# A change to a kernel

A Trainium2 kernel in Tile. Each change is traced through the code before it is run; then its result is given, and at the end why.

## The inputs

From the reference program:

~~~python
D_MODEL = 1024
BATCH = 1
SEQ = 512
DEPTH = 1
N_META = 16
CHUNK = 128
PAD_FRONT = CHUNK - N_META
D_MIX = D_MODEL
RET_HEADS = 4
RET_DK = D_MIX // 2 // RET_HEADS
RET_DV = D_MIX // 2 // RET_HEADS
MLSTM_HEADS = 4
MLSTM_DH = D_MIX // 2 // MLSTM_HEADS
CONV_K = 5
N_EXPERTS = 16
EC_CAPACITY = 2
D_FF = 128 * ((8 * D_MODEL // 3 + 127) // 128)
ROPE_BASE = 10000.0
EPS = 1e-6
NEG = -1e30
RET_QK = RET_HEADS * RET_DK
RET_V = RET_HEADS * RET_DV
ML_W = MLSTM_HEADS * MLSTM_DH
N_GATES = 4 * MLSTM_HEADS
PROJ_SIZES = (RET_QK, RET_QK, RET_V, RET_V, ML_W, ML_W, ML_W, ML_W, N_GATES)
PROJ_COLS = sum(PROJ_SIZES)
SPLIT_AT = tuple(int(s) for s in np.cumsum(PROJ_SIZES)[:-1])
kernel_name = 'hybrid_retention_mlstm_ec_block'
_drawn_inputs = setup_inputs
def setup_inputs(seed: int = 0) -> dict:
    key = jax.random.key(seed)
    ks = jax.random.split(key, 17)
    f32 = jnp.float32
    nrm = jax.random.normal
    x = nrm(ks[0], (BATCH, SEQ, D_MODEL), f32)
    meta_tokens = nrm(ks[1], (N_META, D_MODEL), f32)
    mix_norm_g = 1.0 + 0.05 * nrm(ks[2], (DEPTH, D_MODEL), f32)
    w_in = nrm(ks[3], (DEPTH, D_MODEL, PROJ_COLS), f32) * (D_MODEL ** -0.5)
    f_bias = jnp.tile(jnp.linspace(3.0, 6.0, MLSTM_HEADS, dtype=f32), 2)
    base_gates = jnp.concatenate([jnp.zeros((2 * MLSTM_HEADS,), f32), f_bias])
    b_gates = base_gates[None, :] + 0.1 * nrm(ks[4], (DEPTH, N_GATES), f32)
    conv_w = nrm(ks[5], (DEPTH, CONV_K, 2 * ML_W), f32) * (CONV_K ** -0.5)
    conv_b = 0.01 * nrm(ks[6], (DEPTH, 2 * ML_W), f32)
    scales = 5.0 + jnp.arange(RET_HEADS, dtype=f32)
    gamma_logit = jnp.log(2.0 ** scales - 1.0)
    ret_decay_logit = gamma_logit[None, None, :] + 0.05 * nrm(ks[7], (DEPTH, 2, RET_HEADS), f32)
    ret_gn_g = 1.0 + 0.05 * nrm(ks[8], (DEPTH, RET_V), f32)
    mlstm_gn_g = 1.0 + 0.05 * nrm(ks[9], (DEPTH, ML_W), f32)
    w_out = nrm(ks[10], (DEPTH, D_MIX, D_MODEL), f32) * (D_MIX ** -0.5)
    ffn_norm_g = 1.0 + 0.05 * nrm(ks[11], (DEPTH, D_MODEL), f32)
    w_router = nrm(ks[12], (DEPTH, D_MODEL, N_EXPERTS), f32) * (D_MODEL ** -0.5)
    w_gate = nrm(ks[13], (DEPTH, N_EXPERTS, D_MODEL, D_FF), f32) * (D_MODEL ** -0.5)
    w_up = nrm(ks[14], (DEPTH, N_EXPERTS, D_MODEL, D_FF), f32) * (D_MODEL ** -0.5)
    w_down = nrm(ks[15], (DEPTH, N_EXPERTS, D_FF, D_MODEL), f32) * (D_FF ** -0.5)
    final_norm_g = 1.0 + 0.05 * nrm(ks[16], (D_MODEL,), f32)
    return {'x': x, 'meta_tokens': meta_tokens, 'mix_norm_g': mix_norm_g, 'w_in': w_in,
            'b_gates': b_gates, 'conv_w': conv_w, 'conv_b': conv_b,
            'ret_decay_logit': ret_decay_logit, 'ret_gn_g': ret_gn_g, 'mlstm_gn_g': mlstm_gn_g,
            'w_out': w_out, 'ffn_norm_g': ffn_norm_g, 'w_router': w_router, 'w_gate': w_gate,
            'w_up': w_up, 'w_down': w_down, 'final_norm_g': final_norm_g}
def setup_inputs(seed=0):
    import zlib
    import numpy as np
    out = dict(_drawn_inputs(seed))
    spreads = {}
    factors = {'conv_b': 6.93, 'ret_gn_g': 2.959, 'mlstm_gn_g': 2.676, 'ffn_norm_g': 3.454}
    for name, (base, spread) in spreads.items():
        noise = np.random.default_rng([zlib.crc32(name.encode()), seed]).standard_normal(out[name].shape)
        drawn = base * np.exp(spread * noise) if base else spread * noise
        out[name] = jnp.asarray(drawn.astype(out[name].dtype))
    for name, factor in factors.items():
        out[name] = (out[name] * factor).astype(out[name].dtype)
    return out
~~~

## The kernel

This version passes the check below. Parts that the changes do not touch are left out, as marked.

~~~python
from contextlib import ExitStack
import concourse.bass as bass
import concourse.tile as tile
from concourse import mybir
from concourse._compat import with_exitstack
F32 = mybir.dt.float32
F32R = mybir.dt.float32r
I32 = mybir.dt.int32
U32 = mybir.dt.uint32
AF = mybir.ActivationFunctionType
ALU = mybir.AluOpType
AX = mybir.AxisListType
PSUM = bass.MemoryType.PSUM
DRAM = bass.MemoryType.DRAM
N = 528
NMETA = 16
D = 1024
KT = 8
H = 4
DH = 128
F = 2816
FT = 22
E = 16
CAP = 66
EPS = 1e-6
HALVES = ((0, 256), (256, 272))
TILES = ((0, 128), (128, 128), (256, 16), (272, 128), (400, 128))
OFF = 400
TW = 928
SLABS = 10
RB = 6
RT = 88
@with_exitstack
def block_kernel(ctx: ExitStack, tc: tile.TileContext, a, out):
    nc = tc.nc
    P = 128
    def bcast(ap, n, offset=0):
        return bass.AP(tensor=ap.tensor, offset=ap.offset + offset, ap=[[0, P], [1, n]])
    keep = ctx.enter_context(tc.tile_pool(name="keep", bufs=1))
    dram = ctx.enter_context(tc.tile_pool(name="scratch", bufs=1, space=DRAM))
    u_rows = dram.tile([N, D], F32, name="u_rows")
    h_rows = dram.tile([N, D], F32, name="h_rows")
    ident = keep.tile([P, P], F32, name="ident")
    nc.sync.dma_start(ident, a["ident"])
    eps_t = keep.tile([P, 1], F32, name="eps_t")
    nc.vector.memset(eps_t, EPS)
    idx_t = keep.tile([P, E], I32, name="idx_t")
    val_t = keep.tile([P, E], F32, name="val_t")
# ... lines 49 to 87 stand in the diff
    nc.vector.memset(pick[:, P - 1:P].bitcast(F32), 1.0)
    mhalf = cst.tile([P, 6], F32, name="mhalf")
    nc.gpsimd.memset(mhalf, -0.5)
    w2 = []
    for i in range(2):
        t2h = cst.tile([P, 272], F32R, name=f"w2h{i}")
        t2l = cst.tile([P, 272], F32R, name=f"w2l{i}")
        nc.gpsimd.memset(t2h.bitcast(F32), 0.0)
        nc.gpsimd.memset(t2l.bitcast(F32), 0.0)
        w2.append((t2h, t2l))
    w2n = [0]
    gbias = cst.tile([P, 1], F32, name="gbias")
    wg_raw = gk.tile([P, KT, 4, H], F32, name="wg_raw")
    nc.sync.dma_start(wg_raw.rearrange("p k g h -> p (k g h)"), a["w_in_g"])
    for g in range(4):
        nc.sync.dma_start(gbias[32 * g:32 * g + H], a["b_gates"][g * H:(g + 1) * H])
    conv_w = cst.tile([P, KT, 5], F32, name="conv_w")
    conv_b = cst.tile([P, KT], F32, name="conv_b")
    gn = cst.tile([P, KT], F32, name="gn")
    center = cst.tile([P, P], F32, name="center")
    center_r = cst.tile([P, P], F32R, name="center_r")
    lg = cst.tile([P, 2 * H], F32, name="lg")
    rstd = cst.tile([P, N], F32, name="rstd")
    ssq = cst.tile([P, 5], F32, name="ssq")
    nc.vector.memset(ssq, 1.0)
    rcol = cst.tile([P, 5], F32, name="rcol")
    for i in range(5):
        n = min(P, N - i * P)
        hr = gk.tile([P, D], F32, name="hrow", bufs=2)
# ... lines 117 to 123 stand in the diff
    nc.sync.dma_start(center, a["center"])
    nc.vector.tensor_copy(center_r, center)
    wg_h = gk.tile([P, KT, P], F32R, name="wg_h")
    wg_l = gk.tile([P, KT, P], F32R, name="wg_l")
    nc.gpsimd.memset(wg_h.bitcast(F32), 0.0)
    nc.gpsimd.memset(wg_l.bitcast(F32), 0.0)
    wgh4 = wg_h.rearrange("p k (g c) -> p k g c", g=4)[:, :, :, :H]
    wgl4 = wg_l.rearrange("p k (g c) -> p k g c", g=4)[:, :, :, :H]
    for g in range(4):
        nc.vector.tensor_copy(wgh4[:, :, g], wg_raw[:, :, g])
        nc.vector.tensor_sub(wgl4[:, :, g], wg_raw[:, :, g], wgh4[:, :, g])
    def project(ps, i, h, l):
        l0, ln = HALVES[i]
        for k in range(KT):
            wh = h[:, k * P:(k + 1) * P]
            wl = l[:, k * P:(k + 1) * P]
# ... lines 140 to 151 stand in the diff
    for i in range(4):
        nc.tensor.transpose(pt[:, i * P:(i + 1) * P], rcol[:, i:i + 1].to_broadcast([P, P]), ident)
    nc.vector.tensor_copy(rstd[:, :512], pt)
    pt = psum("acc")
    nc.tensor.transpose(pt[:, :16], rcol[:16, 4:5].to_broadcast([16, P]), ident[:16, :16])
    nc.vector.tensor_copy(rstd[:, 512:], pt[:, :16])
    for i, (l0, ln) in enumerate(HALVES):
        nc.vector.tensor_mul(pre[:, l0:l0 + ln], gps[i][:, :ln], rstd[:, l0:l0 + ln])
# ... lines 160 to 206 stand in the diff
        for t in range(len(TILES)):
            t0 = TILES[t][0]
# ... lines 209 to 257 stand in the diff
                t0 = TILES[t][0]
                o = ps[:, (t - lo) * DH:(t - lo + 1) * DH]
                if mat is ident:
                    nc.tensor.transpose(o, vT[:, t0:t0 + P], ident)
                else:
                    nc.tensor.matmul(o, vT[:, t0:t0 + P], mat, start=True, stop=True)
# ... lines 264 to 276 stand in the diff
                                    op0=ALU.mult, op1=ALU.add)
            for j in range(1, 5):
                nc.vector.scalar_tensor_tensor(acc, xq[:, j:j + N], conv_w[:, c, j:j + 1], acc,
                                               op0=ALU.mult, op1=ALU.add)
# ... lines 281 to 300 stand in the diff
                sl = slice(l0, l0 + ln)
                nc.vector.tensor_mul(t1[:, sl], ps[i][:, :ln], cosr[:, sl])
# ... lines 303 to 321 stand in the diff
            wl = wk.tile([P, 272], F32R, name="wt_l", bufs=3)
        else:
            wh, wl = w2[w2n[0] % 2]
            w2n[0] += 1
        tn = TILES[i][1]
        nc.scalar.activation(wh[:tn, :ln], wf[:tn, :ln], AF.Copy)
        nc.vector.tensor_sub(wl[:tn, :ln], wf[:tn, :ln], wh[:tn, :ln])
        return wh, wl
    def scores(p, i, l0, ln):
        s = psum("s")
        ks = slice(TILES[i][0], TILES[i][0] + P)
        (qh, ql), (kh, kl) = p["q"], p["k"]
        nc.tensor.matmul(s[:, :ln], kh[:, ks], qh[:, l0:l0 + ln], start=True, stop=False)
        nc.tensor.matmul(s[:, :ln], kh[:, ks], ql[:, l0:l0 + ln], start=False, stop=False)
        nc.tensor.matmul(s[:, :ln], kl[:, ks], qh[:, l0:l0 + ln], start=False, stop=True)
        return s
    def weigh(ps, p, i, w, ln, start, stop):
        vh, vl = p["v"]
        nc.tensor.matmul(ps[:, :ln], vh[:, i], w[0][:, :ln], start=start, stop=False)
        nc.tensor.matmul(ps[:, :ln], vl[:, i], w[0][:, :ln], start=False, stop=False)
        nc.tensor.matmul(ps[:, :ln], vh[:, i], w[1][:, :ln], start=False, stop=stop)
# ... lines 343 to 349 stand in the diff
            den = psum("acc")
            use = [[i for i, (t0, tn) in enumerate(TILES) if (t0 < l0 + ln if d == 0 else t0 + tn > l0)]
                   for d in range(2)]
            todo = [(i, d) for i in range(len(TILES)) for d in range(2) if i in use[d]]
            for i, (t0, tn) in enumerate(TILES):
                s = scores(p, i, l0, ln)
                for d in range(2):
                    if i not in use[d]:
                        continue
# ... lines 359 to 365 stand in the diff
                        nc.gpsimd.affine_select(ev, ev, pattern=[[sg, ln]], base=sg * (l0 - t0),
                                                channel_multiplier=-sg, compare_op=ALU.is_ge, fill=0.0)
                    nc.vector.tensor_mul(ev, s[:tn, :ln], ev)
                    w = weights_split(e, i, ln)
                    weigh(ps[d], p, i, w, ln, i == use[d][0], i == use[d][-1])
# ... lines 371 to 413 stand in the diff
            nc.sync.dma_start(sp, spread(vd))
            s2 = sp.rearrange("p r c -> p (r c)")
            nc.gpsimd.tensor_scalar(s2, s2, 1.0 / DH, EPS, op0=ALU.mult, op1=ALU.add)
            nc.gpsimd.tensor_tensor(s2, s2, mhalf[:RT], op=ALU.pow)
# ... lines 418 to 442 stand in the diff
                s = scores(p, i, l0, ln)
                e = wk.tile([P, 272], F32, name="e", bufs=3)
# ... lines 445 to 549 stand in the diff
        nc.vector.tensor_reduce(mx, lt, axis=AX.X, op=ALU.max)
        nc.vector.tensor_tensor(lt, lt, mx[:, :, None].to_broadcast([RT, RB, E]), op=ALU.subtract)
        nc.scalar.activation(lt, lt, AF.Exp)
        nc.vector.tensor_reduce(mx, lt, axis=AX.X, op=ALU.add)
        nc.vector.reciprocal(mx, mx)
        nc.vector.tensor_tensor(lt, lt, mx[:, :, None].to_broadcast([RT, RB, E]), op=ALU.mult)
        at = op.tile([E, N], F32, name="at", bufs=1)
        for hf in range(2):
            pa = pp.tile([P, 512], F32, name="s", bufs=2)
            for b in range(3):
                nc.tensor.transpose(pa[:E, b * RT:(b + 1) * RT], lt[:, 3 * hf + b], ident[:RT, :RT])
            nc.vector.tensor_copy(at[:, hf * 264:(hf + 1) * 264], pa[:E, :264])
        vi = op.tile([48, 72], F32, name="vi", bufs=1)
        nc.vector.memset(vi, 0.0)
        ix = op.tile([E, 72], U32, name="ix", bufs=1)
        for r in range(9):
            sl = slice(8 * r, 8 * r + 8)
            nc.vector.max(out=vi[0:E, sl], in_=at)
            nc.vector.max_index(out=ix[:, sl], in_max=vi[0:E, sl], in_values=at)
            if r < 8:
                nc.vector.match_replace(out=at, in_to_replace=vi[0:E, sl], in_values=at, imm_value=-1.0)
        nc.vector.tensor_copy(vi[32:48], ix)
        pv = pp.tile([P, 512], F32, name="s", bufs=2)
        nc.tensor.transpose(pv[:72, :48], vi, ident[:48, :48])
        nc.vector.tensor_copy(idx_t[:72], pv[:72, 32:48])
        nc.vector.tensor_copy(val_t[:72], pv[:72, 0:E])
        for b in range(RB):
            rows = op.tile([RT, D], F32, name="hr")
            ur = op.tile([RT, D], F32, name="ur")
            for hf in range(2):
                pr = pp.tile([P, 512], F32, name="pj", bufs=2)
                for j in range(4):
                    nc.tensor.transpose(pr[:RT, j * P:(j + 1) * P], hT[:, 4 * hf + j, b * RT:(b + 1) * RT], ident)
                cs = slice(hf * 512, (hf + 1) * 512)
# ... lines 584 to 588 left out
def experts(tc, a, bcast, ident, eps_t, idx_t, val_t, u_rows, h_rows, out):
    nc = tc.nc
    P = 128
    with ExitStack() as ctx:
        sl = ctx.enter_context(tc.tile_pool(name="slabs", bufs=SLABS))
# ... lines 594 to 597 left out
        ps = ctx.enter_context(tc.tile_pool(name="eps", bufs=8, space=PSUM))
        def bank():
            return ps.tile([P, 512], F32, name="bank")
# ... lines 601 to 615 left out
            xh = ex.tile([P, KT, CAP], F32R, name="x_h")
            xl = ex.tile([P, KT, CAP], F32R, name="x_l")
# ... lines 618 to 625 left out
        def wide(w, e, x):
            src = w[e].rearrange("(p k) f -> p k f", k=KT)
# ... lines 628 to 639 left out
        def gate(e, x):
# ... lines 641 to 661 left out
        def down(e, hT):
            src = a["w_down"][e].rearrange("(p r) d -> p (r d)", r=FT)
# ... lines 664 to 686 left out
        for e in range(E):
# ... lines 688 to 690 left out
            hT = hidden(hid)
# ... lines 692 to 708 left out
def _layout(inputs):
# ... lines 710 to 715 left out
    h = np.concatenate([arr("meta_tokens"), arr("x")[0]], axis=0)
    w_in = arr("w_in")[0]
    def feat(c0):
        return w_in[:, c0:c0 + DH].reshape(KT, DH, DH).transpose(1, 0, 2).reshape(DH, KT * DH)
    cols = []
    for b in (2048, 0):
        for hd in range(H):
            cols += [b + c0 + hd * DH for c0 in (0, 512, 1024, 1536)]
    pos = np.arange(N, dtype=f32)
    inv = (f32(10000.0) ** (-np.arange(64, dtype=f32) / f32(64))).astype(f32)
    ang = inv[:, None] * pos[None, :]
    cos, sin = np.cos(ang).astype(f32), np.sin(ang).astype(f32)
    d = np.arange(TW)[None, :] - np.arange(DH)[:, None] - OFF
    parts = lambda v: c(v.reshape(KT, DH).T)
    return {
        "hT": c(h.T).reshape(KT, DH, N),
        "w_in_f": np.stack([feat(x) for x in cols]),
        "h": h,
        "w_in_g": c(w_in[:, 4096:].reshape(KT, DH, 16).transpose(1, 0, 2).reshape(DH, KT * 16)),
        "mix_norm_g": parts(arr("mix_norm_g")[0]),
        "b_gates": c(arr("b_gates")[0].reshape(16, 1)),
        "conv_w": c(arr("conv_w")[0].reshape(5, KT, DH).transpose(2, 1, 0)),
        "conv_b": parts(arr("conv_b")[0]),
        "ret_decay_logit": c(arr("ret_decay_logit")[0].reshape(1, 2 * H)),
        "gn": parts(np.concatenate([arr("ret_gn_g")[0], arr("mlstm_gn_g")[0]])),
        "w_out": c(arr("w_out")[0].reshape(KT, DH, KT, DH).transpose(2, 1, 0, 3).reshape(KT, DH, KT * DH)),
        "ffn_norm_gT": parts(arr("ffn_norm_g")[0]),
        "ffn_norm_g": c(arr("ffn_norm_g")),
        "final_norm_g": c(arr("final_norm_g").reshape(1, D)),
        "w_router": c(arr("w_router")[0].reshape(KT, DH, E).transpose(1, 0, 2)),
        "w_gate": c(arr("w_gate")[0]),
        "w_up": c(arr("w_up")[0]),
        "w_down": c(arr("w_down")[0]),
        "ident": np.eye(DH, dtype=f32),
# ... lines 750 to 757 stand in the diff
    from concourse.bass_utils import run_bass_kernel_spmd
    arrays = _layout(inputs)
    nc = bacc.Bacc("TRN2", target_bir_lowering=False, num_devices=1)
    aps = {n: nc.dram_tensor("in_" + n, v.shape, mybir.dt.from_np(v.dtype), kind="ExternalInput").ap()
           for n, v in arrays.items()}
    out = nc.dram_tensor("out_0", (N - NMETA, D), F32, kind="ExternalOutput").ap()
    with tile.TileContext(nc) as tc:
        block_kernel(tc, aps, out)
    r = run_bass_kernel_spmd(nc, [{"in_" + n: v for n, v in arrays.items()}], core_ids=[0])
    return r.results[0]["out_0"].reshape(1, N - NMETA, D)
~~~

## The check

Each version is built for the chip and then run in the instruction-level simulator with its race detector on. The run must end, and the outputs must be finite and agree with the reference within bounds. A version can fail by a data race, a semaphore race, a deadlock, NaN or inf, wrong values, a read of memory that it has not written, or a refusal by the build. The simulator fills memory that was never written with NaN and refuses most reads of bytes that still belong to an earlier tile. Tile gives a tile its slot at its first write; tiles of one tag take their slots in the order in which the code first writes them, while other ready work may be reordered; a deadlock over slots is found when the kernel is built.

## Change 1, to the kernel above

~~~diff
--- before.py
+++ after.py
@@ -49,39 +49,51 @@
     mixer(tc, a, bcast, ident, eps_t, idx_t, val_t, u_rows, h_rows)
     experts(tc, a, bcast, ident, eps_t, idx_t, val_t, u_rows, h_rows, out)
 def mixer(tc, a, bcast, ident, eps_t, idx_t, val_t, u_rows, h_rows):
-    nc = tc.nc
-    P = 128
     with ExitStack() as ctx:
         tc.swap_default_side()
-        yp = ctx.enter_context(tc.tile_pool(name="yp", bufs=1))
+        mp = ctx.enter_context(tc.tile_pool(name="mp", bufs=1))
+        wp = ctx.enter_context(tc.tile_pool(name="wp", bufs=3))
         tc.swap_default_side()
         pp = ctx.enter_context(tc.tile_pool(name="pp", bufs=1, space=PSUM))
         dr = ctx.enter_context(tc.tile_pool(name="rows", bufs=1, space=DRAM))
-        y_h = yp.tile([P, KT, N], F32R, name="y_h")
-        y_l = yp.tile([P, KT, N], F32R, name="y_l")
         with ExitStack() as mctx:
-            token_mixer(tc, mctx, a, bcast, ident, eps_t, pp, dr, y_h, y_l)
-        out_and_route(tc, a, bcast, ident, eps_t, yp, pp, y_h, y_l, idx_t, val_t, u_rows, h_rows)
-def token_mixer(tc, ctx, a, bcast, ident, eps_t, pp, dr, y_h, y_l):
+            rest = token_mixer(tc, mctx, a, bcast, ident, eps_t, mp, wp, pp, dr)
+        route(tc, a, bcast, ident, eps_t, mp, pp, rest, idx_t, val_t, u_rows, h_rows)
+def weave(slow, fast, ratio, hooks=()):
+    hooks = dict(hooks)
+    n = 0
+    for _ in slow:
+        if n in hooks:
+            hooks.pop(n)()
+        n += 1
+        for _ in range(ratio):
+            if next(fast, None) is None:
+                break
+    for h in sorted(hooks):
+        hooks[h]()
+    for _ in fast:
+        pass
+def token_mixer(tc, ctx, a, bcast, ident, eps_t, mp, wp, pp, dr):
     nc = tc.nc
     P = 128
     cst = ctx.enter_context(tc.tile_pool(name="cst", bufs=1))
-    wp = ctx.enter_context(tc.tile_pool(name="wp", bufs=2))
     early = ExitStack()
     gk = early.enter_context(tc.tile_pool(name="early", bufs=1))
     def psum(tag):
         return pp.tile([P, 512], F32, name=tag, bufs={"pj": 2, "s": 2, "acc": 4}[tag])
-    x_h = cst.tile([P, KT, N], F32R, name="x_h")
-    x_l = cst.tile([P, KT, N], F32R, name="x_l")
+    y_h = mp.tile([P, KT, N], F32R, name="y_h")
+    y_l = mp.tile([P, KT, N], F32R, name="y_l")
+    x_h = mp.tile([P, KT, N], F32R, name="big0")
+    x_l = mp.tile([P, KT, N], F32R, name="big1")
     g_mix = cst.tile([P, KT], F32, name="g_mix")
     nc.sync.dma_start(g_mix, a["mix_norm_g"])
     for k in range(KT):
-        xk = gk.tile([P, N], F32, name="xk", bufs=3)
+        xk = gk.tile([P, N], F32, name="xk", bufs=6)
         nc.sync.dma_start(xk, a["hT"][k])
         nc.scalar.activation(x_h[:, k], xk, AF.Copy, scale=g_mix[:, k:k + 1])
         nc.vector.scalar_tensor_tensor(x_l[:, k], xk, g_mix[:, k:k + 1], x_h[:, k],
                                        op0=ALU.mult, op1=ALU.subtract)
-    ones_f = cst.tile([P, P], F32, name="ones_f")
+    ones_f = mp.tile([P, P], F32, name="ones_f")
     nc.vector.memset(ones_f, 1.0)
     pick = cst.tile([P, 2 * P - 1], F32R, name="pick")
     nc.vector.memset(pick.bitcast(F32), 0.0)
@@ -117,7 +129,6 @@
         nc.sync.dma_start(hr[:n], a["h"][i * P:i * P + n])
         junk = gk.tile([P, D], F32, name="junk")
         nc.scalar.activation(junk[:n], hr[:n], AF.Square, accum_out=ssq[:n, i:i + 1])
-    nc.sync.dma_start(lg, bcast(a["ret_decay_logit"], 2 * H))
     nc.sync.dma_start(conv_w, a["conv_w"])
     nc.sync.dma_start(conv_b, a["conv_b"])
     nc.sync.dma_start(gn, a["gn"])
@@ -140,12 +151,14 @@
             nc.tensor.matmul(ps[:, :ln], wh, x_h[:, k, l0:l0 + ln], start=(k == 0), stop=False)
             nc.tensor.matmul(ps[:, :ln], wh, x_l[:, k, l0:l0 + ln], start=False, stop=False)
             nc.tensor.matmul(ps[:, :ln], wl, x_h[:, k, l0:l0 + ln], start=False, stop=(k == KT - 1))
+            yield 1
     pre = gk.tile([P, N], F32, name="pre")
     wgh = wg_h.rearrange("p k c -> p (k c)")
     wgl = wg_l.rearrange("p k c -> p (k c)")
     gps = [psum("acc") for _ in HALVES]
     for i in range(2):
-        project(gps[i], i, wgh, wgl)
+        for _ in project(gps[i], i, wgh, wgl):
+            pass
     nc.gpsimd.tensor_scalar(rcol, ssq, 1.0 / D, EPS, op0=ALU.mult, op1=ALU.add)
     nc.gpsimd.tensor_tensor(rcol, rcol, mhalf[:, :5], op=ALU.pow)
     pt = psum("acc")
@@ -160,47 +173,42 @@
     nmb_d = dr.tile([2, H, N], F32, name="nmb_d")
     thr_d = dr.tile([2, H, N], F32, name="thr_d")
     gcol = cst.tile([P, len(TILES), 36], F32, name="gcol")
-    def log1p_exp(e, u, t):
-        nc.scalar.activation(t, u, AF.Ln)
-        nc.vector.scalar_tensor_tensor(u, u, 1.0, e, op0=ALU.subtract, op1=ALU.subtract)
-        nc.vector.tensor_sub(u, u, t)
     def gate_rows():
         ones_r = gk.tile([36, N], F32, name="ones_r")
         nc.gpsimd.memset(ones_r, 1.0)
         li = gk.tile([36, N], F32, name="li")
-        fx = gk.tile([36, N], F32, name="fx")
         nc.gpsimd.memset(li, 0.0)
+        w = N + 2 * H
+        fx = gk.tile([P, w], F32, name="fx")
         nc.gpsimd.memset(fx, 0.0)
-        ea = gk.tile([36, N], F32, name="ea")
-        ua = gk.tile([36, N], F32, name="ua")
-        la = gk.tile([36, N], F32, name="la")
-        eg = gk.tile([P, 2 * H], F32, name="eg")
-        ug = gk.tile([P, 2 * H], F32, name="ug")
-        tg = gk.tile([P, 2 * H], F32, name="tg")
-        nc.scalar.activation(fx[0:H], pre[64:68], AF.Identity, bias=gbias[64:68])
-        nc.scalar.activation(fx[32:36], pre[96:100, ::-1], AF.Identity, bias=gbias[96:100])
+        nc.sync.dma_start(fx[:, N:], bcast(a["ret_decay_logit"], 2 * H))
+        ea = gk.tile([P, w], F32, name="ea")
+        ua = gk.tile([P, w], F32, name="ua")
+        la = gk.tile([P, w], F32, name="la")
+        nc.scalar.activation(fx[0:H, :N], pre[64:68], AF.Identity, bias=gbias[64:68])
+        nc.scalar.activation(fx[32:36, :N], pre[96:100, ::-1], AF.Identity, bias=gbias[96:100])
+        nc.scalar.activation(ea, fx, AF.Abs)
+        nc.scalar.activation(ea, ea, AF.Exp, scale=-1.0)
+        nc.vector.tensor_scalar(ua, ea, 1.0, None, op0=ALU.add)
+        nc.scalar.activation(la, ua, AF.Ln)
         nc.scalar.activation(li[0:H], pre[0:H], AF.Identity, bias=gbias[0:H])
         nc.scalar.activation(li[32:36], pre[32:36, ::-1], AF.Identity, bias=gbias[32:36])
-        nc.scalar.activation(ea, fx, AF.Abs)
-        nc.scalar.activation(eg, lg, AF.Abs)
-        nc.scalar.activation(ea, ea, AF.Exp, scale=-1.0)
-        nc.scalar.activation(eg, eg, AF.Exp, scale=-1.0)
-        nc.vector.tensor_scalar(ua, ea, 1.0, None, op0=ALU.add)
-        nc.vector.tensor_scalar(ug, eg, 1.0, None, op0=ALU.add)
-        log1p_exp(ea, ua, la)
-        log1p_exp(eg, ug, tg)
-        nc.vector.scalar_tensor_tensor(lg, lg, 0.0, ug, op0=ALU.min, op1=ALU.add)
+        nc.vector.scalar_tensor_tensor(ua, ua, 1.0, ea, op0=ALU.subtract, op1=ALU.subtract)
+        nc.vector.tensor_sub(ua, ua, la)
         nc.vector.scalar_tensor_tensor(fx, fx, 0.0, ua, op0=ALU.min, op1=ALU.add)
+        nc.vector.tensor_copy(lg[:, :H], fx[:, N:N + H])
+        nc.vector.tensor_scalar(lg[:, H:], fx[:, N + H:], -1.0, None, op0=ALU.mult)
         bc = gk.tile([36, N], F32, name="bc")
-        nc.vector.tensor_tensor_scan(bc, ones_r, fx, 0.0, ALU.mult, ALU.add)
+        mx = gk.tile([36, N], F32, name="mx")
+        nc.vector.tensor_tensor_scan(bc, ones_r, fx[:36, :N], 0.0, ALU.mult, ALU.add)
         nc.vector.tensor_sub(li, li, bc)
-        nc.vector.tensor_tensor_scan(ea, ones_r, li, 0.0, ALU.mult, ALU.max)
+        nc.vector.tensor_tensor_scan(mx, ones_r, li, 0.0, ALU.mult, ALU.max)
         nat = gk.tile([36, 3, N], F32, name="nat")
         nc.gpsimd.memset(nat, 0.0)
         def natural(s, src, sc):
             nc.vector.tensor_scalar(nat[0:H, s], src[0:H], sc, None, op0=ALU.mult)
             nc.vector.tensor_scalar(nat[32:36, s], src[32:36, ::-1], sc, None, op0=ALU.mult)
-        natural(0, ea, -1.0)
+        natural(0, mx, -1.0)
         natural(1, li, 1.0)
         for d in range(2):
             nc.sync.dma_start(nmb_d[d], nat[32 * d:32 * d + H, 0])
@@ -209,49 +217,55 @@
             pt = psum("acc")
             nc.tensor.transpose(pt[:, :36], nat[:, 1, t0:t0 + P], ident[:36, :36])
             nc.vector.tensor_copy(gcol[:, t], pt[:, :36])
-        nc.vector.tensor_add(bc, bc, ea)
+        nc.vector.tensor_add(bc, bc, mx)
         nc.scalar.activation(bc, bc, AF.Exp, scale=-1.0)
         natural(2, bc, 1.0)
         for d in range(2):
             nc.sync.dma_start(thr_d[d], nat[32 * d:32 * d + H, 2])
+        nc.sync.dma_start(thr, thr_d.rearrange("d h (p c) -> p (d h) c", c=6))
+    thr = cst.tile([RT, 2 * H, 6], F32, name="thr")
     gate_rows()
     early.close()
     wk = ctx.enter_context(tc.tile_pool(name="wk", bufs=2, reuse_waits="tile"))
     cosr = cst.tile([P, N], F32, name="cosr")
     sinr = cst.tile([P, N], F32, name="sinr")
-    nc.sync.dma_start(cosr, a["cos"])
-    nc.sync.dma_start(sinr, a["sin"])
-    dpos = cst.tile([P, TW], F32, name="dpos")
-    dneg = cst.tile([P, TW], F32, name="dneg")
-    nc.sync.dma_start(dpos, a["dpos"])
-    nc.sync.dma_start(dneg, a["dneg"])
-    def feature(j):
-        t = wp.tile([P, KT * P], F32, name="w_raw", bufs=3)
-        nc.gpsimd.dma_start(t, a["w_in_f"][j])
+    dtab = cst.tile([P, TW], F32, name="dtab")
+    def load_tables():
+        nc.sync.dma_start(cosr, a["cos"])
+        nc.sync.dma_start(sinr, a["sin"])
+        nc.sync.dma_start(dtab, a["dtab"])
+        nc.gpsimd.tensor_mul(cosr, cosr, rstd)
+        nc.gpsimd.tensor_mul(sinr, sinr, rstd)
+    def piece(src):
+        t = wp.tile([P, KT * P], F32, name="w_raw", bufs=2)
+        nc.scalar.dma_start(t, src)
         h = wp.tile([P, KT * P], F32R, name="w_h")
         l = wp.tile([P, KT * P], F32R, name="w_l")
         nc.scalar.activation(h, t, AF.Copy)
         nc.gpsimd.tensor_sub(l, t, h)
-        ps = [psum("pj") for _ in HALVES]
+        return h, l
+    def feature(j, ps):
+        h, l = piece(a["w_in_f"][j])
         for i in range(2):
-            project(ps[i], i, h, l)
-        return ps
-    def scaled(j, name, bufs=2, pad=0):
-        ps = feature(j)
-        t = wk.tile([P, N + 2 * pad], F32, name=name, bufs=bufs)
+            ps.append(psum("pj"))
+            yield from project(ps[i], i, h, l)
+    def scaled(j, t, pad=0):
+        ps = []
+        yield from feature(j, ps)
         for i, (l0, ln) in enumerate(HALVES):
             nc.vector.tensor_mul(t[:, pad + l0:pad + l0 + ln], ps[i][:, :ln], rstd[:, l0:l0 + ln])
-        return t
     def halves(fp, scale, tag):
         h = wk.tile([P, N], F32R, name=tag + "_h")
         l = wk.tile([P, N], F32R, name=tag + "_l")
         nc.vector.tensor_scalar(h, fp, scale, None, op0=ALU.mult)
         nc.vector.scalar_tensor_tensor(l, fp, scale, h, op0=ALU.mult, op1=ALU.subtract)
         return h, l
-    def values(j, mat):
-        vT = scaled(j, "vT", 1)
+    def values(j, mat, p):
+        vT = wk.tile([P, N], F32, name="vT", bufs=1)
+        yield from scaled(j, vT)
         vh = wk.tile([P, len(TILES), DH], F32R, name="v_h")
         vl = wk.tile([P, len(TILES), DH], F32R, name="v_l")
+        p["v"] = vh, vl
         for lo, hi in ((0, 3), (3, 5)):
             ps = psum("s")
             for t in range(lo, hi):
@@ -264,13 +278,17 @@
             v = ps[:, :(hi - lo) * DH].rearrange("p (t c) -> p t c", c=DH)
             nc.scalar.activation(vh[:, lo:hi], v, AF.Copy)
             nc.vector.tensor_sub(vl[:, lo:hi], v, vh[:, lo:hi])
-        return vh, vl
-    def mlstm_project(hd):
-        qk = []
+            yield 1
+    def mlstm_project(p, hd):
+        nmb = wk.tile([P, 2, N], F32, name="nmb")
+        nc.sync.dma_start(nmb, bass.AP(tensor=nmb_d.tensor, offset=nmb_d[0, hd].offset,
+                                       ap=[[0, P], [H * N, 2], [1, N]]))
+        p["nmb"] = nmb
         for s in range(2):
-            xq = scaled(4 * hd + s, "xq", 2, 2)
+            xq = wk.tile([P, N + 4], F32, name="xq")
             nc.gpsimd.memset(xq[:, 0:2], 0.0)
             nc.gpsimd.memset(xq[:, N + 2:N + 4], 0.0)
+            yield from scaled(4 * hd + s, xq, 2)
             c = s * H + hd
             acc = wk.tile([P, N], F32, name="acc")
             nc.vector.tensor_scalar(acc, xq[:, 0:N], conv_w[:, c, 0:1], conv_b[:, c:c + 1],
@@ -281,20 +299,17 @@
             th = xq[:, :N]
             nc.scalar.activation(th, acc, AF.Tanh, scale=0.5)
             nc.vector.scalar_tensor_tensor(acc, th, 1.0, acc, op0=ALU.add, op1=ALU.mult)
-            qk.append(halves(acc, 0.5 * DH ** -0.5 if s == 0 else 0.5, "q" if s == 0 else "k"))
-        v = values(4 * hd + 2, ident)
-        gate = scaled(4 * hd + 3, "gate", 3)
+            p["qk"[s]] = halves(acc, 0.5 * DH ** -0.5 if s == 0 else 0.5, "qk"[s])
+        yield from values(4 * hd + 2, ident, p)
+        gate = wk.tile([P, N], F32, name="gate", bufs=3)
+        yield from scaled(4 * hd + 3, gate)
         nc.scalar.activation(gate, gate, AF.Tanh, scale=0.5)
-        nmb = []
-        for d in range(2):
-            t = wk.tile([P, N], F32, name=f"nmb{d}")
-            nc.sync.dma_start(t, bcast(nmb_d[d, hd:hd + 1], N))
-            nmb.append(t)
-        return dict(q=qk[0], k=qk[1], v=v, gate=gate, nmb=nmb)
-    def retention_project(hd):
-        qk = []
+        p["gate"] = gate
+    def retention_project(p, hd):
+        dec = wk.tile([P, TW], F32, name="dec", bufs=1)
         for s in range(2):
-            ps = feature(16 + 4 * hd + s)
+            ps = []
+            yield from feature(16 + 4 * hd + s, ps)
             t1 = wk.tile([P, N], F32, name="xq")
             t2 = wk.tile([P, N], F32, name="acc")
             for i, (l0, ln) in enumerate(HALVES):
@@ -303,19 +318,20 @@
                 nc.vector.tensor_mul(t2[0:64, sl], ps[i][64:128, :ln], sinr[64:128, sl])
                 nc.vector.tensor_mul(t2[64:128, sl], ps[i][0:64, :ln], sinr[0:64, sl])
             nc.gpsimd.tensor_add(t1, t1, t2)
-            qk.append(halves(t1, DH ** -0.5 if s == 0 else 1.0, "q" if s == 0 else "k"))
-        v = values(16 + 4 * hd + 2, center)
-        gate = scaled(16 + 4 * hd + 3, "gate", 3)
+            p["qk"[s]] = halves(t1, DH ** -0.5 if s == 0 else 1.0, "qk"[s])
+        yield from values(16 + 4 * hd + 2, center, p)
+        gate = wk.tile([P, N], F32, name="gate", bufs=3)
+        yield from scaled(16 + 4 * hd + 3, gate)
         th = wk.tile([P, N], F32, name="acc")
         nc.scalar.activation(th, gate, AF.Tanh, scale=0.5)
         nc.vector.scalar_tensor_tensor(gate, th, 1.0, gate, op0=ALU.add, op1=ALU.mult)
-        dec = wk.tile([P, TW], F32, name="dec", bufs=1)
-        nc.gpsimd.tensor_scalar(dec, dneg, lg[:, H + hd:H + hd + 1], None, op0=ALU.mult)
-        nc.vector.scalar_tensor_tensor(dec, dpos, lg[:, hd:hd + 1], dec, op0=ALU.mult, op1=ALU.add)
+        p["gate"] = gate
+        nc.gpsimd.tensor_scalar(dec, dtab, lg[:, H + hd:H + hd + 1], None, op0=ALU.mult)
+        nc.vector.scalar_tensor_tensor(dec, dtab, lg[:, hd:hd + 1], dec, op0=ALU.mult, op1=ALU.min)
         nc.scalar.activation(dec, dec, AF.Exp)
         nc.gpsimd.affine_select(dec, dec, pattern=[[1, TW]], base=-OFF, channel_multiplier=-1,
                                 compare_op=ALU.not_equal, fill=2.0)
-        return dict(q=qk[0], k=qk[1], v=v, gate=gate, dec=dec)
+        p["dec"] = dec
     def weights_split(wf, i, ln):
         if TILES[i][1] == P:
             wh = wk.tile([P, 272], F32R, name="wt_h", bufs=3)
@@ -343,7 +359,7 @@
     def spread(ap2):
         return ap2.rearrange("r (p c) -> p r c", c=6)
     def mlstm_attend(p, hd):
-        num = [wk.tile([P, N], F32, name=f"num{d}") for d in range(2)]
+        num = []
         drow = wk.tile([2, N], F32, name="drow", bufs=1)
         for l0, ln in HALVES:
             ps = [psum("acc") for _ in range(2)]
@@ -359,7 +375,7 @@
                     full = (t0 + tn - 1 <= l0) if d == 0 else (t0 >= l0 + ln - 1)
                     e = wk.tile([P, 272], F32, name="e", bufs=3)
                     ev = e[:tn, :ln]
-                    nc.scalar.activation(ev, p["nmb"][d][:tn, l0:l0 + ln], AF.Exp,
+                    nc.scalar.activation(ev, p["nmb"][:tn, d, l0:l0 + ln], AF.Exp,
                                          bias=gcol[:tn, i, 32 * d + hd:32 * d + hd + 1])
                     if not full:
                         sg = 1 if d == 0 else -1
@@ -371,43 +387,44 @@
                     pk = pick[:, P - 1 - d:2 * P - 1 - d]
                     nc.tensor.matmul(den[:, :ln], pk, w[0][:, :ln], start=(i, d) == todo[0], stop=False)
                     nc.tensor.matmul(den[:, :ln], pk, w[1][:, :ln], start=False, stop=(i, d) == todo[-1])
+                    yield 1
             nc.scalar.activation(drow[:, l0:l0 + ln], den[:2, :ln], AF.Abs)
             for d in range(2):
+                if l0 == 0:
+                    num.append(wk.tile([P, N], F32, name="num", bufs=4))
                 nc.scalar.activation(num[d][:, l0:l0 + ln], ps[d][:, :ln], AF.Copy)
         dd = dr.tile([2, N], F32, name="den_d", bufs=2)
         nc.sync.dma_start(dd, drow)
-        sp = wk.tile([RT, 2, 2, 6], F32, name="sp")
-        nc.sync.dma_start(sp[:, 0], spread(dd))
-        nc.sync.dma_start(sp[:, 1], spread(thr_d[:, hd]))
-        nc.vector.tensor_tensor(sp[:, 0], sp[:, 0], sp[:, 1], op=ALU.max)
-        nc.vector.tensor_scalar(sp[:, 0], sp[:, 0], 2.0, None, op0=ALU.mult)
-        nc.vector.reciprocal(sp[:, 1], sp[:, 0])
+        sp = wk.tile([RT, 2, 6], F32, name="sp")
+        nc.sync.dma_start(sp, spread(dd))
+        nc.vector.tensor_tensor(sp, sp, thr[:, hd::H], op=ALU.max)
+        nc.vector.tensor_scalar(sp, sp, 2.0, None, op0=ALU.mult)
+        nc.vector.reciprocal(sp, sp)
         rd = dr.tile([2, N], F32, name="rden_d", bufs=2)
-        nc.sync.dma_start(spread(rd), sp[:, 1])
+        nc.sync.dma_start(spread(rd), sp)
         p["num"] = num
-        p["rb"] = []
-        for d in range(2):
-            rb = wk.tile([P, N], F32, name="rb", bufs=3)
-            nc.sync.dma_start(rb, bcast(rd[d:d + 1], N))
-            p["rb"].append(rb)
-    def variance(p, k, ps, direct):
-        sq = wk.tile([P, N], F32, name="sqv", bufs=1)
-        z = wk.tile([P, N], F32, name="z", bufs=3)
-        for i, (l0, ln) in enumerate(HALVES):
-            nc.scalar.activation(sq[:, l0:l0 + ln], ps[i][:, :ln], AF.Square)
-            nc.scalar.activation(z[:, l0:l0 + ln], ps[i][:, :ln], AF.Copy, scale=gn[:, k:k + 1])
-        var = [psum("acc") for _ in HALVES]
-        for i, (l0, ln) in enumerate(HALVES):
-            nc.tensor.matmul(var[i][:, :ln], ones_f, sq[:, l0:l0 + ln], start=True, stop=True)
-        rb = wk.tile([P, N], F32, name="rb", bufs=3)
+        rb = wk.tile([P, 2, N], F32, name="rb2", bufs=1)
+        nc.sync.dma_start(rb, bass.AP(tensor=rd.tensor, offset=rd.offset, ap=[[0, P], [N, 2], [1, N]]))
+        p["rb"] = rb
+    def variance(p, k, ps, i, direct, z):
+        l0, ln = HALVES[i]
+        if i == 0:
+            p["sq"] = wk.tile([P, N], F32, name="sqv", bufs=1)
+            p["vrow"] = wk.tile([1, N], F32, name="vrow", bufs=1)
+            p["rb"] = wk.tile([P, N], F32, name="rb")
+            p["z"] = z
+        sq, vrow, rb = p["sq"], p["vrow"], p["rb"]
+        h = slice(l0, l0 + ln)
+        nc.scalar.activation(sq[:, h], ps[:, :ln], AF.Square)
+        var = psum("acc")
+        nc.tensor.matmul(var[:, :ln], ones_f, sq[:, h], start=True, stop=True)
         if direct:
-            for i, (l0, ln) in enumerate(HALVES):
-                nc.scalar.activation(rb[:, l0:l0 + ln], var[i][:, :ln], AF.Sqrt, scale=1.0 / DH, bias=eps_t)
-                nc.vector.reciprocal(rb[:, l0:l0 + ln], rb[:, l0:l0 + ln])
+            nc.scalar.activation(rb[:, h], var[:, :ln], AF.Sqrt, scale=1.0 / DH, bias=eps_t)
+            nc.vector.reciprocal(rb[:, h], rb[:, h])
         else:
-            vrow = wk.tile([1, N], F32, name="vrow", bufs=1)
-            for i, (l0, ln) in enumerate(HALVES):
-                nc.scalar.activation(vrow[:, l0:l0 + ln], var[i][:1, :ln], AF.Copy)
+            nc.scalar.activation(vrow[:, h], var[:1, :ln], AF.Copy)
+        nc.scalar.activation(z[:, h], ps[:, :ln], AF.Copy, scale=gn[:, k:k + 1])
+        if i == 1 and not direct:
             vd = dr.tile([1, N], F32, name="var_d", bufs=2)
             nc.sync.dma_start(vd, vrow)
             sp = wk.tile([RT, 1, 6], F32, name="spv")
@@ -418,25 +435,22 @@
             rd = dr.tile([1, N], F32, name="rstd_d", bufs=2)
             nc.sync.dma_start(spread(rd), sp)
             nc.sync.dma_start(rb, bcast(rd, N))
-        p["z"] = z
-        p["rb"] = rb
     def mlstm_norm(p, hd):
         n0, n1 = p["num"]
-        nc.vector.tensor_mul(n0, n0, p["rb"][0])
-        nc.gpsimd.tensor_mul(n1, n1, p["rb"][1])
+        nc.vector.tensor_mul(n0, n0, p["rb"][:, 0])
+        nc.gpsimd.tensor_mul(n1, n1, p["rb"][:, 1])
         nc.vector.tensor_add(n0, n0, n1)
         nc.vector.scalar_tensor_tensor(n0, p["gate"], 1.0, n0, op0=ALU.add, op1=ALU.mult)
         nh, nl = y_h[:, H + hd], y_l[:, H + hd]
         nc.vector.tensor_copy(nh, n0)
         nc.gpsimd.tensor_sub(nl, n0, nh)
-        ps = [psum("acc") for _ in HALVES]
         for i, (l0, ln) in enumerate(HALVES):
-            nc.tensor.matmul(ps[i][:, :ln], center_r, nh[:, l0:l0 + ln], start=True, stop=False)
-            nc.tensor.matmul(ps[i][:, :ln], center_r, nl[:, l0:l0 + ln], start=False, stop=True)
-        variance(p, H + hd, ps, False)
+            ps = psum("acc")
+            nc.tensor.matmul(ps[:, :ln], center_r, nh[:, l0:l0 + ln], start=True, stop=False)
+            nc.tensor.matmul(ps[:, :ln], center_r, nl[:, l0:l0 + ln], start=False, stop=True)
+            variance(p, H + hd, ps, i, False, n0)
     def retention_attend(p, hd):
-        out = []
-        for l0, ln in HALVES:
+        for h, (l0, ln) in enumerate(HALVES):
             ps = psum("acc")
             for i, (t0, tn) in enumerate(TILES):
                 o = l0 - t0 + OFF
@@ -445,105 +459,128 @@
                 nc.vector.tensor_mul(e[:tn, :ln], s[:tn, :ln], p["dec"][:tn, o:o + ln])
                 w = weights_split(e, i, ln)
                 weigh(ps, p, i, w, ln, i == 0, i == len(TILES) - 1)
-            out.append(ps)
-        variance(p, hd, out, hd == H - 1)
-    def finish(p, k):
-        z = p["z"]
+                yield 1
+            if h == 0:
+                z = wk.tile([P, N], F32, name="num", bufs=4)
+            variance(p, hd, ps, h, hd >= H - 2, z)
+            if hd == H - 1:
+                finish(p, hd, h)
+    def finish(p, k, half=None):
+        sl = slice(0, N) if half is None else slice(HALVES[half][0], HALVES[half][0] + HALVES[half][1])
+        z = p["z"][:, sl]
         if k < H:
-            nc.vector.scalar_tensor_tensor(z, z, 0.5, p["rb"], op0=ALU.mult, op1=ALU.mult)
-            nc.vector.tensor_mul(z, z, p["gate"])
+            nc.vector.scalar_tensor_tensor(z, z, 0.5, p["rb"][:, sl], op0=ALU.mult, op1=ALU.mult)
+            nc.vector.tensor_mul(z, z, p["gate"][:, sl])
         else:
-            nc.vector.tensor_mul(z, z, p["rb"])
-        nc.scalar.activation(y_h[:, k], z, AF.Copy)
-        nc.vector.tensor_sub(y_l[:, k], z, y_h[:, k])
+            nc.vector.tensor_mul(z, z, p["rb"][:, sl])
+        nc.scalar.activation(y_h[:, k, sl], z, AF.Copy)
+        nc.vector.tensor_sub(y_l[:, k, sl], z, y_h[:, k, sl])
     units = [("m", hd) for hd in range(H)] + [("r", hd) for hd in range(H)]
-    st = []
+    st = [dict() for _ in units]
     def prj(u):
         kind, hd = units[u]
-        if u == H:
-            nc.gpsimd.tensor_mul(cosr, cosr, rstd)
-            nc.gpsimd.tensor_mul(sinr, sinr, rstd)
-        st.append(mlstm_project(hd) if kind == "m" else retention_project(hd))
+        return mlstm_project(st[u], hd) if kind == "m" else retention_project(st[u], hd)
     def att(u):
         kind, hd = units[u]
-        if kind == "m":
-            mlstm_attend(st[u], hd)
-        else:
-            retention_attend(st[u], hd)
+        return mlstm_attend(st[u], hd) if kind == "m" else retention_attend(st[u], hd)
     def fin(u):
         kind, hd = units[u]
         finish(st[u], hd if kind == "r" else H + hd)
+    wr = mp.tile([P, KT, E], F32, name="wr")
+    g_ffn = mp.tile([P, KT], F32, name="g_ffn")
+    wo = {}
+    def out_matmul(dt, ks, i):
+        l0, ln = HALVES[i]
+        ps = psum("pj")
+        for j, k in enumerate(ks):
+            h = wo[dt][0][:, k * P:(k + 1) * P]
+            l = wo[dt][1][:, k * P:(k + 1) * P]
+            nc.tensor.matmul(ps[:, :ln], h, y_h[:, k, l0:l0 + ln], start=(j == 0), stop=False)
+            nc.tensor.matmul(ps[:, :ln], h, y_l[:, k, l0:l0 + ln], start=False, stop=False)
+            nc.tensor.matmul(ps[:, :ln], l, y_h[:, k, l0:l0 + ln], start=False, stop=(j == len(ks) - 1))
+            yield ps
+    def out_project():
+        hT = mp.tile([P, KT, N], F32, name="big0")
+        wl7 = mp.tile([P, KT, 2, P], F32R, name="big1")
+        order = (4, 5, 6, 7, 0, 1, 2)
+        for dt in range(KT):
+            wo[dt] = piece(a["w_out"][dt])
+            xT = wk.tile([P, N], F32, name="acc")
+            nc.sync.dma_start(xT, a["hT"][dt])
+            for c in range(2):
+                eng = nc.gpsimd if c else nc.vector
+                eng.tensor_copy(wl7[:, dt, c], wo[dt][c][:, 3 * P:4 * P])
+            for i, (l0, ln) in enumerate(HALVES):
+                for ps in out_matmul(dt, order, i):
+                    yield 1
+                nc.vector.tensor_add(hT[:, dt, l0:l0 + ln], ps[:, :ln], xT[:, l0:l0 + ln])
+        st.append((hT, wl7))
+    for _ in prj(0):
+        pass
     n = len(units)
-    prj(0)
     for u in range(n):
+        hooks = {}
+        if u == 2:
+            hooks[0] = load_tables
+        if u >= 1 and units[u - 1][0] == "m":
+            hooks[5] = lambda v=u - 1: mlstm_norm(st[v], units[v][1])
+        if u >= 2 and units[u - 2][0] == "m":
+            hooks[1] = lambda v=u - 2: fin(v)
+        if u >= 1 and units[u - 1][0] == "r":
+            hooks[0 if u == n - 1 else 5] = lambda v=u - 1: fin(v)
         if u + 1 < n:
-            prj(u + 1)
-        att(u)
-        if u >= 1 and units[u - 1][0] == "m":
-            mlstm_norm(st[u - 1], units[u - 1][1])
-        if u >= 2:
-            fin(u - 2)
-    fin(n - 2)
-    fin(n - 1)
-def out_and_route(tc, a, bcast, ident, eps_t, yp, pp, y_h, y_l, idx_t, val_t, u_rows, h_rows):
+            weave(att(u), prj(u + 1), 5 if units[u][0] == "m" else 6, hooks)
+        else:
+            nc.sync.dma_start(wr, a["w_router"])
+            nc.sync.dma_start(g_ffn, a["ffn_norm_gT"])
+            for k in range(KT):
+                nc.gpsimd.tensor_scalar(wr[:, k], wr[:, k], g_ffn[:, k:k + 1], None, op0=ALU.mult)
+            weave(att(u), out_project(), 6, hooks)
+    hT, wl7 = st[-1]
+    lgp = [psum("acc") for _ in HALVES]
+    sacc = wk.tile([P, N], F32, name="xq")
+    for dt in range(KT):
+        sq = wk.tile([P, N], F32, name="acc")
+        for i, (l0, ln) in enumerate(HALVES):
+            sl = slice(l0, l0 + ln)
+            ps = psum("pj")
+            nc.tensor.matmul(ps[:, :ln], wl7[:, dt, 0], y_h[:, 3, sl], start=True, stop=False)
+            nc.tensor.matmul(ps[:, :ln], wl7[:, dt, 0], y_l[:, 3, sl], start=False, stop=False)
+            nc.tensor.matmul(ps[:, :ln], wl7[:, dt, 1], y_h[:, 3, sl], start=False, stop=True)
+            nc.vector.tensor_add(hT[:, dt, sl], ps[:, :ln], hT[:, dt, sl])
+            nc.tensor.matmul(lgp[i][:E, :ln], wr[:, dt], hT[:, dt, sl], start=(dt == 0), stop=(dt == KT - 1))
+        if dt == 0:
+            nc.scalar.activation(sacc[:, :N], hT[:, dt], AF.Square)
+        else:
+            nc.scalar.activation(sq, hT[:, dt], AF.Square)
+            nc.vector.tensor_add(sacc[:, :N], sacc[:, :N], sq)
+    ls = mp.tile([48, N], F32, name="ls")
+    nc.gpsimd.memset(ls, 0.0)
+    for i, (l0, ln) in enumerate(HALVES):
+        ssp = psum("s")
+        nc.tensor.matmul(ssp[:, :ln], ones_f, sacc[:, l0:l0 + ln], start=True, stop=True)
+        nc.vector.tensor_copy(ls[0:E, l0:l0 + ln], lgp[i][:E, :ln])
+        nc.scalar.activation(ls[32:48, l0:l0 + ln], ssp[:E, :ln], AF.Copy)
+    return hT, ls
+def route(tc, a, bcast, ident, eps_t, mp, pp, rest, idx_t, val_t, u_rows, h_rows):
     nc = tc.nc
     P = 128
+    hT, ls = rest
     with ExitStack() as ctx:
         tc.swap_default_side()
         op = ctx.enter_context(tc.tile_pool(name="op", bufs=2))
         tc.swap_default_side()
-        ones = op.tile([P, P], F32, name="ones", bufs=1)
-        nc.vector.memset(ones, 1.0)
-        g_ffn = op.tile([P, KT], F32, name="g_ffn", bufs=1)
-        nc.sync.dma_start(g_ffn, a["ffn_norm_gT"])
-        wr = op.tile([P, KT, P], F32, name="wr", bufs=1)
-        nc.gpsimd.memset(wr, 0.0)
-        wr0 = op.tile([P, KT, E], F32, name="wr0", bufs=1)
-        nc.sync.dma_start(wr0, a["w_router"])
-        for k in range(KT):
-            nc.gpsimd.tensor_scalar(wr[:, k, :E], wr0[:, k], g_ffn[:, k:k + 1], None, op0=ALU.mult)
         g_row = op.tile([P, D], F32, name="g_row", bufs=1)
-        nc.sync.dma_start(g_row, bcast(a["ffn_norm_g"], D))
-        hT = op.tile([P, KT, N], F32, name="hT2", bufs=1)
-        order = (4, 5, 6, 7, 0, 1, 2, 3)
-        lg = [pp.tile([P, 512], F32, name="acc", bufs=4) for _ in HALVES]
-        ss = [pp.tile([P, 512], F32, name="acc", bufs=4) for _ in HALVES]
-        for dt in range(KT):
-            raw = op.tile([P, KT * P], F32, name="wo_raw", bufs=3)
-            nc.sync.dma_start(raw, a["w_out"][dt])
-            xT = op.tile([P, N], F32, name="xT")
-            nc.sync.dma_start(xT, a["hT"][dt])
-            wh = op.tile([P, KT * P], F32R, name="wo_h")
-            wl = op.tile([P, KT * P], F32R, name="wo_l")
-            nc.scalar.activation(wh, raw, AF.Copy)
-            nc.gpsimd.tensor_sub(wl, raw, wh)
-            sq = op.tile([P, N], F32, name="sq2")
-            for i, (l0, ln) in enumerate(HALVES):
-                ps = pp.tile([P, 512], F32, name="pj", bufs=2)
-                for j, k in enumerate(order):
-                    h = wh[:, k * P:(k + 1) * P]
-                    l = wl[:, k * P:(k + 1) * P]
-                    nc.tensor.matmul(ps[:, :ln], h, y_h[:, k, l0:l0 + ln], start=(j == 0), stop=False)
-                    nc.tensor.matmul(ps[:, :ln], h, y_l[:, k, l0:l0 + ln], start=False, stop=False)
-                    nc.tensor.matmul(ps[:, :ln], l, y_h[:, k, l0:l0 + ln], start=False, stop=(j == KT - 1))
-                nc.vector.tensor_add(hT[:, dt, l0:l0 + ln], ps[:, :ln], xT[:, l0:l0 + ln])
-                nc.scalar.activation(sq[:, l0:l0 + ln], hT[:, dt, l0:l0 + ln], AF.Square)
-                nc.tensor.matmul(lg[i][:, :ln], wr[:, dt], hT[:, dt, l0:l0 + ln],
-                                 start=(dt == 0), stop=(dt == KT - 1))
-                nc.tensor.matmul(ss[i][:, :ln], ones, sq[:, l0:l0 + ln],
-                                 start=(dt == 0), stop=(dt == KT - 1))
-        ls = op.tile([48, N], F32, name="ls", bufs=1)
-        nc.vector.memset(ls, 0.0)
-        for i, (l0, ln) in enumerate(HALVES):
-            nc.vector.tensor_copy(ls[0:E, l0:l0 + ln], lg[i][:E, :ln])
-            nc.scalar.activation(ls[32:48, l0:l0 + ln], ss[i][:E, :ln], AF.Copy)
+        nc.gpsimd.dma_start(g_row, bcast(a["ffn_norm_g"], D))
+        mh = op.tile([RT, RB], F32, name="mh", bufs=1)
+        nc.gpsimd.memset(mh, -0.5)
         pt = pp.tile([P, 512], F32, name="s", bufs=2)
         for b in range(RB):
             nc.tensor.transpose(pt[:RT, b * 48:(b + 1) * 48], ls[:, b * RT:(b + 1) * RT], ident[:48, :48])
         ptv = pt[:RT, :RB * 48].rearrange("p (b c) -> p b c", c=48)
         rc = op.tile([RT, RB], F32, name="rc", bufs=1)
-        nc.scalar.activation(rc, ptv[:, :, 32], AF.Sqrt, scale=1.0 / D, bias=eps_t[:RT])
-        nc.vector.reciprocal(rc, rc)
+        nc.vector.tensor_scalar(rc, ptv[:, :, 32], 1.0 / D, EPS, op0=ALU.mult, op1=ALU.add)
+        nc.gpsimd.tensor_tensor(rc, rc, mh, op=ALU.pow)
         lt = op.tile([RT, RB, E], F32, name="lt", bufs=1)
         nc.vector.tensor_tensor(lt, ptv[:, :, 0:E], rc[:, :, None].to_broadcast([RT, RB, E]), op=ALU.mult)
         mx = op.tile([RT, RB], F32, name="mx", bufs=1)
@@ -750,8 +787,7 @@
         "center": (np.eye(DH) - 1.0 / DH).astype(f32),
         "cos": np.concatenate([cos, cos]),
         "sin": np.concatenate([sin, -sin]),
-        "dpos": np.maximum(d, 0).astype(f32),
-        "dneg": np.maximum(-d, 0).astype(f32),
+        "dtab": d.astype(f32),
     }
 def kernel(**inputs):
     import concourse.bacc as bacc
~~~

### Trace

1. Hunks, in order.
- `mixer`: pools `mp` (bufs 1) and `wp` (bufs 3) now live outside `token_mixer`; `weave` is new; `x_h`/`x_l` move to tags `big0`/`big1`, and `ones_f` to `mp`; `xk` has 6 buffers.
- The `lg` load is removed; `project` becomes a generator.
- `gate_rows`: `fx`, `ea`, `ua`, `la` become [128, 536] and carry the decay logits in columns 528..535; `mx` and `thr` are new.
- `load_tables` and `piece` are new; `feature`, `scaled`, `values` and both projections become generators, `values` and the projections filling `p`; `dtab` replaces `dpos`/`dneg`; `nmb` is [P,2,N].
- Attends yield per step; `num` is one tag of 4; `sp`, `rb2` and `variance` work differently; `finish` takes a half.
- `out_project` runs beside the last attend; feature block 3 is added afterwards from `wl7`; `route` takes `hT`, `ls`.

2. Does the decay survive? `fx` is memset whole, then `bcast(a["ret_decay_logit"], 2 * H)` fills 8 columns on all partitions. `ua` ends as (u-1)-e-ln(u) = -log1p(e), and min(fx,0)+ua is log-sigmoid. `lg[:, :H]` copies it and `lg[:, H:]` negates it. For d = 5, d*lg_f is negative and d*(-lg_b) positive, so `ALU.min` takes the forward one. For d = -5 it takes 5*lg_b. At d = 0 the select writes 2.0. Equivalent to the old sum.

3. Are the gate rows intact? Scans take `fx[:36, :N]`, and `mx` replaces the reuse of `ea`. Rows 4..31 start from zero memsets, so everything read is written and finite.

4. `thr_d` is [2,4,528]; the `(d h)` view has index 4d+h. `thr[:, hd::H]` picks hd and hd+4, shape [88,2,6], equal to `sp`. The `nmb` AP steps H*N over d from `nmb_d[0, hd]`; `rd` steps N. Both match [2,N] blocks. `rd.tensor` on a DRAM tile was already what `bcast(rd, N)` read.

5. Loop run. mLSTM half 0 has 2+5 = 7 steps, half 1 has 5+3 = 8, so 15 yields; retention has 10. A projection yields 4*16+2 = 66. With ratio 5, 75 steps exceed 66, so `prj(u+1)` ends inside `att(u)`; with ratio 6, 60 leaves 6 to drain. `dec` (bufs 1) is first written after the last yield, hence after the previous attend's `dec` reads in the code. No circular wait there.

6. Hooks: u=1 has norm(0) at 5; u=2 has tables at 0, fin(0) at 1, norm(1) at 5; u=3 has fin(1) at 1, norm(2) at 5; u=4 has fin(2) at 1, norm(3) at 5; u=5 has fin(3) at 1, fin(4) at 5; u=6 has fin(5) at 5; u=7 has fin(6) at 0. Unit 7 finishes itself by halves. `load_tables` at u=2 precedes the first use in `prj(4)`, woven at u=3. In `weave` the hook at 0 runs before the first `next(fast)`, so `y_h[:, 2]` is written before `out_project` reads it. Blocks 4..7 are done by u=5.

7. PSUM tag `acc`, 4 banks: can norm inside `att(u)` deadlock? At hook 5 the attend holds `ps[0]`, `ps[1]`, `den`; the norm's `ps` is the fourth. `var` wants a fifth. `z` copies out of `ps` after the `vrow` copy in the code, but needs `ps` and `n0`, whose readers `nh`, `nl` do not need `var`. So `z` is ready work and frees the bank. The attend's seventh step also needs no new `acc` bank. No cycle is forced.

8. Tag `s`: the attend can hold one bank over a yield and `values` another; its second group waits for evacuation of its first, which depends on nothing from the attend. Tag `pj`: a feature holds two until its multiplies; `out_matmul` uses one at a time. Total 2+2+4 = 8 banks.

9. SBUF tags. `num`: n0, n1 of u-1 and two of u make 4; n0 of u-2 left at hook 1, before the allocation following the seventh yield. `gate`: u, u+1, u+2 make 3. `rb2`: norm(u-1) reads it at hook 5, and the next load is at the end of `att(u)`. `rb`, `sqv`, `vrow` are drained likewise. q, k, v need 2.

10. `big0`/`big1`: last reads of `x_h`, `x_l` are in `prj(7)`, emitted in full before `out_project` writes `hT` and `wl7`; `wl7` is 8192 bytes in a 16896 slot. The old pool scope no longer bounds them, and the slot release does that job.

11. Space, bytes per partition with 32-byte padding.
- keep 672; mp 4*16896+512+512+32+2112 = 70752; wp 8*4096 = 32768.
- cst: 32+1024+32+4352+32+160+32+32+512+512+32+2112+32+32+736+192+2112+2112+3712 = 17792.
- wk: nmb 8448, xq 4288, acc 4224, q/k 16896, vT 2112, v 10240, gate 6336, dec 3712, wt 6528, e 3264, num 8448, drow 2112, sp 128, rb2 4224, sqv 2112, vrow 2112, rb 4224, spv 64 = 89472.
- Total 211456. The Trainium skill's SBUF page gives about 208 KiB usable. It fits with about 1,400 left, so any hidden reservation above that would refuse the build. `early` holds fewer bytes than `wk`, so its phase is smaller.

12. Output tail. The first pass sums blocks 4,5,6,7,0,1,2 plus `xT`; the second adds block 3 from `wl7[:, dt, 0]` and `[:, dt, 1]`, copied from columns 384..511 of both halves. All eight blocks and three product terms are present. `lgp` has M=16, written and read on `[:E]` only, in two separate banks, so by the PSUM page's zero-region rule neither start clears the other. `sacc` starts at dt = 0 by Square, then adds; `ones_f` in `mp` sums partitions. The `sq` of dt = 0 is never written and so takes no slot.

13. Operands: GpSimd touches `cosr`, `l`, `wl7`, `rc`, `ls`, all SBUF; `rc` is first evacuated from PSUM by VectorE, and the PSUM page's ban on GpSimd is met. `rc` as (ss/D+EPS)^-0.5 equals the old reciprocal root. `ls` rows 16..31 are memset before the transposes. Lines 584 to 588 are left out and cannot be checked for removed names.

14. Weighing: no fault follows on every schedule. The nearest dangers are the margin of about 1,400 bytes and the `acc` pressure of step 7. The riskiest new access is `out_project` reading `y_h[:, 2]` while unit 7 attends; `hooks[0 if u == n - 1 else 5]` closes it by placing the finish first. The forecast is a pass.

Verdict before the run: it passes the check (chance of passing: 77 in 100).

### Result

The version deadlocked.

~~~text
DeadlockException: Deadlock detected!
Tile sqv_3058 (needed by I-3061, InstActivation from kernel.py::418) is waiting for a slot of tag 'sqv' (without tag= or offset=, a tile's tag is its name) of pool 'wk' (bufs=1); all of that tag's slots are held by sqv_3027.
Tile dec_3320 (needed by I-3737, InstTensorScalarPtr from kernel.py::329) is waiting for a slot of tag 'dec' (without tag= or offset=, a tile's tag is its name) of pool 'wk' (bufs=1); all of that tag's slots are held by dec_2853.
Tile wt_h_3467 (needed by I-3469, InstActivation from kernel.py::343) is waiting for a slot of tag 'wt_h' (without tag= or offset=, a tile's tag is its name) of pool 'wk' (bufs=3); all of that tag's slots are held by wt_h_3313, wt_h_3352, wt_h_3436.
Tile e_3595 (needed by I-3596, InstTensorTensor from kernel.py::459) is waiting for a slot of tag 'e' (without tag= or offset=, a tile's tag is its name) of pool 'wk' (bufs=3); all of that tag's slots are held by e_3465, e_3507, e_3563.
Tile s_3637 (needed by I-3638, InstMatmult from kernel.py::277) is waiting for a slot of tag 's' (without tag= or offset=, a tile's tag is its name) of pool 'pp' (bufs=2); all of that tag's slots are held by s_3591, s_3620.
Tile q_h_3847 (needed by I-3849, InstTensorScalarPtr from kernel.py::260) is waiting for a slot of tag 'q_h' (without tag= or offset=, a tile's tag is its name) of pool 'wk' (bufs=2); all of that tag's slots are held by q_h_2946, q_h_3413.
Tile big1_4199 (needed by I-4208, InstTensorCopy from kernel.py::512) is waiting for a slot of tag 'big1' (without tag= or offset=, a tile's tag is its name) of pool 'mp' (bufs=1); all of that tag's slots are held by big1_88.
Tile k_h_3970 (needed by I-3972, InstTensorScalarPtr from kernel.py::260) is waiting for a slot of tag 'k_h' (without tag= or offset=, a tile's tag is its name) of pool 'wk' (bufs=2); all of that tag's slots are held by k_h_3098, k_h_3535.
[cut]
~~~

## Trying a fix

The message, cut at its end, has `sqv_3058` waiting for `sqv_3027` in a tag of one slot. Hook 5 fires at the sixth yield. A retention half has five, so at u=4 `att(4)` resumes, runs `variance` for half 0 and takes `sqv_3027`, kept for half 1. Only then does `mlstm_norm` of unit 3 ask for `sqv_3058`. Half 1's `var` comes later in tag `acc` than the norm's `var`, which needs `sqv_3058`: a circle. `vrow` has the same slip. The change's hook placement set it off. With one slot in each of these tags, the norm must not run between half 0's `variance` and half 1's: index 4 puts it wholly before half 0's. Second buffers for both tags would add 4224 bytes, against about 1,400 left.

~~~diff
--- before.py
+++ after.py
@@ -524,5 +524,5 @@
             hooks[0] = load_tables
         if u >= 1 and units[u - 1][0] == "m":
-            hooks[5] = lambda v=u - 1: mlstm_norm(st[v], units[v][1])
+            hooks[5 if units[u][0] == "m" else 4] = lambda v=u - 1: mlstm_norm(st[v], units[v][1])
         if u >= 2 and units[u - 2][0] == "m":
             hooks[1] = lambda v=u - 2: fin(v)
~~~

At u=4 the norm now fires at the fifth yield and finishes with `sqv` and `vrow` before `att(4)` first writes its own. One `acc` bank is held then, so its `ps` and `var` fit. `num` holds two tiles of unit 3 and then `z`, within four. No bytes are added, and u=1 to u=3 stay as they were. The remaining risk is a second fault hidden in the cut message or in the tail. Chance of passing: 85 in 100.

The patched version passed the check.

The run confirms that emitting the norm at the fifth yield of `att(4)` removes the circle; the patched version was not run on a chip. The patch cures the fault for the check. It gives up only the norm's place one step later at u=4 and keeps the weaving and the per-half `variance`. No run tested `vrow` alone, and the second buffers that the try rejected were not tried. The code shows no other hook that needs mending.

## Why change 1 failed

The deciding rules are the check's own: a slot is free only after the last use of its tile, and tiles of one tag are first written in code order. A tile of a one-slot tag that stays open over a yield therefore must not wait, through a second tag, for code that a hook inserts and that itself needs that slot. In the passing kernel `variance` did both halves in one call, and `mlstm_norm` ran after `att(u)`, so neither could open inside the other.

On a chip. The build stops while the instructions are being ordered, so no program exists and nothing reaches a chip.

The trace in hindsight. One sentence of step 9 is false: "`rb`, `sqv`, `vrow` are drained likewise." It assumed that one unit's variance finishes before another's begins. Step 6 had already listed norm(3) at 5 for u=4, and step 5 gives a retention attend 10 yields, five per half. Writing out the attend's sixth step at u=4 would have shown the two units' `variance` calls interleaved.

Step 7 asked the right question, whether the norm inside `att(u)` can deadlock, but counted only an mLSTM attend with `ps[0]`, `ps[1]` and `den`. The retention attend at u=4, which opens its own `variance` between yields, was never tried, so "No cycle is forced" holds for the mLSTM attend and is false for the norm at u=4. With it falls step 14's "no fault follows on every schedule". Step 14 ranked the space margin and `acc` pressure as the dangers. The yield counts of step 5 hold, and they were enough to find the fault. The patched version changes only which of those yields the norm follows at u=4.

To carry over. When a helper that fills a bufs=1 tile is split into per-half calls inside a generator, list every hook that can fire between the halves and allocates the same tag. Then check whether the first tile's last read waits for anything the inserted code must do with the second tile, by data or by its order in another shared tag. With more buffers, ask the same wherever the open tiles already fill the slots.
